# A change to a kernel

A Trainium2 kernel in raw Bass. Each change is traced through the code before it is run; then its result is given, and at the end why.

## The inputs

From the reference program:

~~~python
D_MODEL = 1024
BATCH = 1
SEQ = 256
DEPTH = 2
N_EVEN = (DEPTH + 1) // 2
N_ODD = DEPTH // 2
GLA_HEADS = 4
GLA_DK = 64
GLA_DV = 128
GLA_GATE_RANK = 16
GLA_GATE_TAU = 16.0
GLA_CHUNK = 64
DSA_HEADS = 4
DSA_HEAD_DIM = 128
IDX_HEADS = 8
IDX_DIM = 64
DSA_TOPK = 256
POOL_WINDOWS = (2, 4, 8, 16)
POOL_GROUPS = 4
POOL_CH = 128
SB_HEADS = 4
SB_HEAD_DIM = 128
BLOCK_Q = 128
ROPE_THETA = 10000.0
NORM_EPS = 1e-6
D_FF = ((8 * D_MODEL + 3 * 256 - 1) // (3 * 256)) * 256
AB_SPLITS = (GLA_HEADS * GLA_DK, GLA_HEADS * GLA_DK, GLA_HEADS * GLA_DV, GLA_GATE_RANK,
             GLA_HEADS * GLA_DV,
             DSA_HEADS * DSA_HEAD_DIM, DSA_HEADS * DSA_HEAD_DIM, DSA_HEADS * DSA_HEAD_DIM,
             IDX_HEADS * IDX_DIM, IDX_DIM, IDX_HEADS)
AB_IN = sum(AB_SPLITS)
D_MIX_AB = GLA_HEADS * GLA_DV + DSA_HEADS * DSA_HEAD_DIM
CD_SPLITS = (POOL_GROUPS * POOL_CH, SB_HEADS * SB_HEAD_DIM, SB_HEADS * SB_HEAD_DIM,
             SB_HEADS * SB_HEAD_DIM)
def setup_inputs(seed=0):
    out = dict(first_inputs(seed))
    for name, value in second_inputs(seed + 1).items():
        if name != "x":
            out[name + "_2"] = value
    return out
def setup_inputs(seed=0):
    import zlib
    import numpy as np
    out = dict(_drawn_inputs(seed))
    spreads = {}
    factors = {'gla_gate_b': 8.0,
     'dsa_q_norm': 5.413,
     'dsa_k_norm': 6.76,
     'sb_q_norm': 5.036,
     'sb_k_norm': 4.875,
     'lambda_q1_2': 6.035,
     'lambda_k1_2': 5.227,
     'lambda_q2_2': 2.91,
     'attn_subln_g_2': 4.968,
     'ffn_norm_g_2': 4.506,
     'final_norm_g_2': 2.716}
    for name, (base, spread) in spreads.items():
        noise = np.random.default_rng([zlib.crc32(name.encode()), seed]).standard_normal(out[name].shape)
        drawn = base * np.exp(spread * noise) if base else spread * noise
        out[name] = __import__('jax').numpy.asarray(drawn.astype(out[name].dtype))
    for name, factor in factors.items():
        out[name] = (out[name] * factor).astype(out[name].dtype)
    return out
~~~

## The kernel

This version passes the check below. Parts that the changes do not touch are left out, as marked.

~~~python
import math
import concourse.bass as bass
from concourse import mybir
from concourse.alu_op_type import AluOpType as ALU
F32 = mybir.dt.float32
F32R = mybir.dt.float32r
I32 = mybir.dt.int32
ACT = mybir.ActivationFunctionType
AX = mybir.AxisListType.X
T = 256
M = 16
L = T + M
D = 1024
KC = D // 128
FF = 2816
EPS = 1e-6
RING = 6
SLOT = 4096
# ... lines 19 to 33 left out
TILES = ((0, 128), (128, 128), (256, 16))
# ... lines 35 to 45 left out
def offsets(table):
    at, out = 0, {}
# ... lines 48 to 52 left out
TAIL, REST = 432, 98
# ... lines 54 to 82 left out
ADA_AT = {x: n for n, x in enumerate(ADAS)}
SPLIT = ("q2", "k2", "v2", "cx", "cc", "cb")
SPLIT_UNITS = [(name, z) for name in SPLIT for z in range(4)]
SPLIT_AT = {x: n for n, x in enumerate(SPLIT_UNITS)}
NSPLIT = 6
# ... lines 88 to 97 stand in the diff
        if i < 11:
            out += [("up", i, j, u) for j in range(2) for u in range(2)]
        if i:
# ... lines 101 to 106 left out
class Use:
    def __init__(self, t, full, n, taken, before, done):
        self.t, self.full, self.n, self.taken, self.before, self.done = t, full, n, taken, before, done
# ... lines 110 to 116 left out
class Banks:
    def __init__(self, nc):
        self.t = [nc.alloc_psum_tensor(f"P{i}", [128, 512], F32) for i in range(NBANK)]
        self.full = [nc.alloc_semaphore(f"full{i}") for i in range(NBANK)]
        self.taken = [nc.alloc_semaphore(f"taken{i}") for i in range(NBANK)]
        self.n_full, self.n_taken = [0] * NBANK, [0] * NBANK
        self.turn, self.held, self.uses = 0, {}, {}
    def take(self, key, takers=1, hold=False):
        while self.turn % NBANK in self.held.values():
            self.turn += 1
        i = self.turn % NBANK
        self.turn += 1
        before = self.n_taken[i]
        self.n_full[i] += 1
        self.n_taken[i] += takers
        if hold:
            self.held[key] = i
        assert key not in self.uses, key
        self.uses[key] = Use(self.t[i], self.full[i], self.n_full[i], self.taken[i], before, self.n_taken[i])
        return self.uses[key]
    def drop(self, key):
        del self.held[key]
    def __getitem__(self, key):
        return self.uses[key]
class Slot:
    def __init__(self, t, sem, n, prev, r=None):
        self.t, self.sem, self.n, self.prev, self.left, self.r = t, sem, n, prev, None, r
# ... lines 144 to 147 left out
class Ring:
    def __init__(self, nc):
        with nc.sbuf_tensor("RING_R", [128, RING, SLOT], F32R) as r:
            self.r = r
        self.t = nc.alloc_sbuf_tensor("RING_T", [128, RING, SLOT], F32)
        self.sems = [nc.alloc_semaphore(f"weights{i}") for i in range(RING)]
        self.slots, n, there = {}, [0] * RING, [None] * RING
        for j, key in enumerate(LOADS):
            i = j % RING
            n[i] += 64 if key in QUARTERS else 16
            there[i] = self.slots[key] = Slot(self.t[:, i, :], self.sems[i], n[i], there[i], self.r[:, i, :])
    def __getitem__(self, key):
        return self.slots[key]
class Scratch:
    def __init__(self, t):
        self.t, self.at = t, 0
    def take(self, *shape, at=None):
        n = math.prod(shape)
        o = self.at if at is None else at
        if at is None:
            self.at += n
        a = self.t[:, o:o + n]
        if len(shape) == 1:
            return a
        names = "abcd"[:len(shape)]
        spec = f"p ({' '.join(names)}) -> p {' '.join(names)}"
        return a.rearrange(spec, **{c: s for c, s in zip(names[1:], shape[1:])})
# ... lines 175 to 178 left out
SEMS = [
    "first_used", "vecs", "cols_in", "cond_in", "ones_in", "consts", "x", "pos", "narrow", "small", "gup", "later", "poolw", "ex0", "ex1", "ex2", "ex3", "ex4", "last0", "last1", "last2", "last3", "last4", "last5", "lastu0", "lastu1", "out",
    "czeros", "cols", "cond", "ada", "mod", "xr", "sa", "square", "squares", "ln", "rs", "hs", "hn",
    "angle", "trig", "g1one", "iwt", "gate_a", "gate_d", "decay_a", "decay_d", "cosm", "rope", "qeke", "kdqd", "atzero", "at", "relu", "score",
# ... lines 183 to 189 stand in the diff
    def __init__(self, nc, A, out):
        sbt = nc.alloc_sbuf_tensor
        self.A, self.out = A, out
        self.sem = {n: nc.alloc_semaphore(n) for n in SEMS}
        with nc.sbuf_tensor("TAIL", [128, TAIL + SLOT], F32) as t:
# ... lines 195 to 199 left out
        with nc.sbuf_tensor("CB_R", [128, D], F32R) as r:
# ... lines 201 to 203 left out
        self.RS = sbt("RS", [128, 4, L + REST], F32)[:, :, 0:L]
        n = max(KC * (L + SMALL) + LN, SLOT)
        with nc.sbuf_tensor("HWC_R", [128, n], F32R) as r:
            self.HWCR = r
        self.HWC = sbt("HWC", [128, n], F32)
        self.H = self.HWC[:, 0:KC * L].rearrange("p (k t) -> p k t", k=KC)
# ... lines 210 to 212 left out
        self.X = sbt("X", [128, KC, L], F32)
        self.ring = Ring(nc)
        self.banks = Banks(nc)
        self.unit_left, self.down_at = ({}, {}), {}
        with nc.sbuf_tensor("SCR0", [128, 21440], F32) as t:
# ... lines 218 to 220 left out
        self.ffn = []
        for i in (1, 3):
            with nc.sbuf_tensor(f"SCR{i}", [128, 2600], F32) as t:
                with nc.sbuf_tensor(f"SCF{i}", [128, 4096 + 5 * 2048 + 3072], F32R) as r:
                    self.ffn.append(FfnViews(Scratch(t), Scratch(r)))
            if i == 1:
# ... lines 227 to 238 stand in the diff
        places = (*self.ex.EX, self.TAIL, self.HWC[:, 0:SLOT])
        keys = (("g", 0, 3), ("u", 0, 3), ("d", 0, 2), ("d", 0, 1), ("d", 0, 3))
        self.first = {x: Slot(t, self.sem[f"ex{i}"], 16, None) for i, (x, t) in enumerate(zip(keys, places))}
        for x, p, i in zip(BESIDE, keys[3:5], (3, 4)):
            self.first[x] = Slot(places[i], self.sem[f"ex{i}"], 32, self.first[p])
    def cc(self, name, a=0, b=None):
        if name in LOFF:
            o, n = LOFF[name]
            return self.CL[:, o:o + n]
        o, n = COFF[name]
        return self.C[:, o + a:o + (n if b is None else b)]
    def vv(self, name, a=0, b=None):
        o, n = VOFF[name]
        return self.VC[:, o + a:o + (n if b is None else b)]
# ... lines 253 to 262 left out
class AbViews:
    def __init__(self, s):
# ... lines 265 to 271 left out
        self.bufs = [s.take(4, 512), s.take(4, 512)]
# ... lines 273 to 280 left out
        self.V = s.take(2, 512)
        self.AT = s.take(2, 4, 128)
# ... lines 283 to 299 left out
class FfnViews:
    def __init__(self, s, r):
        self.HH = r.take(2, KC, T)
        self.UN = r.take(NU, 2, 1024)
        self.HR = r.take(NHD, 2, T)
        self.HF = s.take(2, T)
        self.SG = s.take(4, T)
class CdViews:
    def __init__(self, s):
        self.MIX = s.take(KC, T)
        self.PW = s.take(4, 128)
        self.bufs = [s.take(4, 512), s.take(4, 512)]
        self.Q, self.K = s.take(4, T), s.take(4, T)
        self.V = s.take(2, 512)
        self.U, self.WA = s.take(4, L), s.take(4, L)
        self.Z, self.LB, self.AB = s.take(4, 384), s.take(4, 384), s.take(4, 384)
# ... lines 316 to 334 stand in the diff
        self.AFF, self.MSK, self.SV = s.take(3, 16), s.take(3, 16), s.take(3, 16)
        self.mx, self.sm = s.take(3), s.take(3)
        self.WK = s.take(6 + L)
        self.m8 = s.take(8)
        self.OH = s.take(3, E_N * CAP)
        assert 4 + KC * L <= s.at <= 2432, s.at
        s.at = 2432
        self.EX = [s.take(SLOT, at=s.at), s.take(SLOT, at=s.at + SLOT)]
        o = s.at + 2 * SLOT
        self.OG, self.OGT, self.Y = s.take(3, E_N * 64), s.take(8, L), s.take(2, D)
        assert s.at <= o, s.at
        s.at = o
        self.XF = s.take(2, D, at=s.at)
        self.FT = s.take(3, D)
        self.XG = [s.take(KC, (GATHERS[0][1] - GATHERS[0][0]) * CAP)]
        s.at = 14336
        self.EX.append(s.take(SLOT, at=s.at))
        self.XG += [s.take(KC, (b - a) * CAP) for a, b, _ in GATHERS[1:]]
        odd = s.take(16, CAP)
        self.XT = s.take(D, at=s.at)
        self.HT, self.SG = s.take(2, 512), s.take(2, 512)
        self.HD = [s.take(16, CAP), odd]
        self.ss, self.fr = s.take(2, 2), s.take(2, 4)
        assert s.at <= 21440, s.at
def pe_bank(nc, k, key, takers=1, hold=False):
    u = k.banks.take(key, takers, hold)
    if u.before:
        nc.tensor.wait_ge(u.taken, u.before)
    return u
def pe_busy(nc, k, u, n, cols=256):
    for _ in range(n):
        nc.tensor.matmul(u.t[:, 0:cols], k.cc("ones"), k.C[:, 0:cols], start=True, stop=True)
def pe_chunk(nc, k, key, wap, j, h, n, hn=None, busy=0):
    u = pe_bank(nc, k, key)
    pe_busy(nc, k, u, busy)
    for c in range(KC):
        if hn is not None:
            nc.tensor.wait_ge(k.sem["hn"], hn + c + 1)
        ins = nc.tensor.matmul(u.t[:, 0:n], wap[:, c, j * 128:(j + 1) * 128], h[:, c, :], start=c == 0, stop=c == KC - 1)
# ... lines 374 to 378 left out
        ins = nc.tensor.matmul(u.t[0:m, :], h[:, c, r:r + m], wap[:, c, :], start=c == 0, stop=c == KC - 1)
    ins.then_inc(u.full, 1)
    return u
class PeStat:
    def __init__(self, nc, k, name, c0):
        self.nc, self.k, self.name, self.c0, self.n, self.u = nc, k, name, c0, 0, None
    def upto(self, n):
        nc, k, c0 = self.nc, self.k, self.c0
        if self.u is None and n > 0:
            self.u = pe_bank(nc, k, ("rms", self.name), hold=True)
        while self.n < n:
            c = self.n
            nc.tensor.wait_ge(k.sem["square"], SQ[self.name] + c + 1)
            ins = nc.tensor.matmul(self.u.t[:, 0:L - c0], k.cc("ones"), k.H[:, c, c0:L], start=c == 0, stop=c == KC - 1)
            self.n += 1
            if self.n == KC:
                ins.then_inc(self.u.full, 1)
                k.banks.drop(("rms", self.name))
# ... lines 397 to 400 left out
    nc.tensor.matmul(u.t[:, 0:m], k.cc("ones"), squares, start=True, stop=True).then_inc(u.full, 1)
# ... lines 402 to 404 left out
def pe_out_stat(nc, k, name, c0):
    u = pe_bank(nc, k, ("rms", name))
    nc.tensor.wait_ge(k.sem["squares"], 6 * OUT_STATS.index(name) + 6)
    nc.tensor.matmul(u.t[:, 0:L - c0], k.cc("ones"), k.H[:, 0, c0:L], start=True, stop=False)
    nc.tensor.wait_ge(k.sem["square"], SQ[name] + KC)
    nc.tensor.matmul(u.t[:, 0:L - c0], k.cc("ones"), k.H[:, KC - 1, c0:L], start=False, stop=True).then_inc(u.full, 1)
# ... lines 411 to 417 left out
def pe_ab(nc, k):
    pe, s, v, P, ring = nc.tensor, k.sem, k.ab, k.banks, k.ring
    ones = k.cc("ones")
# ... lines 421 to 472 left out
        ins = pe.matmul(u.t[:, 256 * i:256 * i + 256], v.G1[0:17, i * 128:(i + 1) * 128], k.GUP[:, :], start=True, stop=True)
# ... lines 474 to 486 left out
        ins = pe.transpose(u.v(2, 8)[:, i, :], v.IWR[0:8, i * 128:(i + 1) * 128], k.cc("ident")[0:8, 0:8])
# ... lines 488 to 655 left out
def pe_ffn(nc, k, layer):
    pe, s, v, P = nc.tensor, k.sem, k.ffn[layer], k.banks
# ... lines 658 to 670 left out
    def gate_up_first():
        uses = [pe_bank(nc, k, ("gu", layer, j)) for j in range(2)]
# ... lines 673 to 692 left out
    def gate_up(i):
        for j in range(2):
            u = pe_bank(nc, k, ("gu", layer, 2 * i + j))
            for z in range(2):
                n, uh, ul = unit()
                o = u.t[:, z * T:(z + 1) * T]
                for c in range(KC):
                    wh, wl = uh[:, c * 128:(c + 1) * 128], ul[:, c * 128:(c + 1) * 128]
                    pe.matmul(o, wh, v.HH[:, 0, c, :], start=c == 0, stop=False)
                    pe.matmul(o, wh, v.HH[:, 1, c, :], start=False, stop=False)
                    ins = pe.matmul(o, wl, v.HH[:, 0, c, :], start=False, stop=c == KC - 1)
                if z == 0:
                    alone(ins, n)
# ... lines 706 to 712 stand in the diff
            n, uh, ul = unit()
            pe.wait_ge(s["hid"], base_f + f + 1)
            for m in range(8):
                o = bb[m // 2].t[:, (m % 2) * T:(m % 2 + 1) * T]
                wh, wl = uh[:, m * 128:(m + 1) * 128], ul[:, m * 128:(m + 1) * 128]
                pe.matmul(o, wh, v.HR[:, f % NHD, 0, :], start=f == 0 and m % 2 == 0, stop=False, skip_group_check=True)
                pe.matmul(o, wh, v.HR[:, f % NHD, 1, :], start=False, stop=False, skip_group_check=True)
# ... lines 720 to 726 stand in the diff
    gate_up_first()
    for i in range(1, 11):
# ... lines 729 to 737 stand in the diff
        w = ring[name]
        if j == 0:
            pe.wait_ge(w.sem, w.n)
        u = pe_chunk(nc, k, (name, j), w.v(KC, 512), j, k.HX, T, hn, 8 if hn else 0)
# ... lines 742 to 756 left out
    for hd in range(4):
        u = pe_bank(nc, k, ("z", hd))
        pe.matmul(u.t[:, 0:256], v.K[:, hd, 0:128], v.Q[:, hd, :], start=True, stop=True)
        pe.matmul(u.t[:, 256:384], v.K[:, hd, 128:256], v.Q[:, hd, 128:256], start=True, stop=True).then_inc(u.full, 1)
# ... lines 761 to 764 left out
    after = k.cc("after")
# ... lines 766 to 784 left out
    for g in range(4):
        u = pe_bank(nc, k, ("pooled", g))
        pe.matmul(u.t[:, 0:T], v.PW[:, g, :], v.W4[g][:, g, M:L], start=True, stop=True).then_inc(u.full, 1)
    for i in range(4):
        pe.wait_ge(P["values", i].taken, P["values", i].done)
        pe.wait_ge(P["pooled", i].taken, P["pooled", i].done)
    pe_out_proj(nc, k, "cd", [("cdo", 0), ("cdo", 1)], v.MIX, T)
# ... lines 792 to 813 stand in the diff
                    pe.wait_ge(s["dhl"], c + 1)
                ins = pe.matmul(u.t[:, 0:L], uh[:, c * 128:(c + 1) * 128], v.HL[:, c, :], start=False, stop=c == KC - 1)
# ... lines 816 to 830 left out
    def rope(name, src, j):
        u = pe_bank(nc, k, ("rope", name, j))
        pe.wait_ge(P[name, j].taken, P[name, j].done)
        pe.matmul(u.t[:, 0:L], k.cc("rot64"), src[:, j, :], start=True, stop=True).then_inc(u.full, 1)
# ... lines 835 to 860 left out
    def attend(hd):
        pe.wait_ge(s["drope"], 4 + hd + 1)
# ... lines 863 to 867 left out
    def turn_p(hd):
        P0 = v.PB[hd % 2][0]
        for j, (kr, km) in enumerate(TILES):
            u = pe_bank(nc, k, ("turn", hd, j))
            for i, (r, m) in enumerate(TILES):
                if j == 0:
                    pe.wait_ge(s["asoft"], 12 * hd + 4 * i + 4)
                ins = pe.transpose(u.t[0:km, r:r + m], P0[0:m, i, kr:kr + km], k.cc("ident")[0:m, 0:m])
            ins.then_inc(u.full, 1)
    def pv(hd):
# ... lines 878 to 881 left out
        if hd == 0:
            for j in range(3):
                t = P["v2", j]
                pe.wait_ge(t.taken, t.done)
        for j, (kr, km) in enumerate(TILES):
            ins = pe.matmul(u.t[:, 0:L], v.V[0:km, j, hd * 128:(hd + 1) * 128], v.AT[0:km, hd % 2, j, :], start=j == 0, stop=j == 2)
# ... lines 888 to 893 stand in the diff
    attend(0)
    rows(1)
# ... lines 896 to 922 left out
    pe.wait_ge(s["onorm"], 4)
# ... lines 924 to 928 left out
def pe_experts(nc, k):
    pe, s, v, P, ring = nc.tensor, k.sem, k.ex, k.banks, k.ring
    ident, ones = k.cc("ident"), k.cc("ones")
# ... lines 932 to 934 left out
    for c in range(KC):
        pe.wait_ge(s["hn"], HN["ffn2"] + c + 1)
        ins = pe.matmul(u.t[0:16, 0:L], k.WS[:, c, :], k.H[:, c, :], start=c == 0, stop=c == KC - 1)
# ... lines 938 to 942 left out
        ins = pe.transpose(u.v(3, 16)[0:m, i, :], v.LG[0:16, r:r + m], ident[0:16, 0:16])
# ... lines 944 to 955 left out
        ins = pe.transpose(u.t[0:16, r:r + m], v.AFF[0:m, i, :], ident[0:m, 0:m])
# ... lines 957 to 963 left out
        ins = pe.transpose(u.v(3, 16)[0:m, i, :], v.WK[0:16, 6 + r:6 + r + m], ident[0:16, 0:16])
# ... lines 965 to 1117 left out
def act_out(nc, u, dst, src, f=ACT.Copy, **kw):
    nc.scalar.wait_ge(u.full, u.n)
    nc.scalar.activation(dst, src, f, **kw).then_inc(u.taken, 1)
def act_rms(nc, k, name, ps, n, a):
    i, s, u = RMS_AT[name], k.sem, k.banks["rms", name]
# ... lines 1123 to 1125 left out
    nc.scalar.activation(a, a, ACT.Exp, scale=-0.5).then_inc(s["ln"], 1)
def act_stat(nc, k, name, c0):
    act_rms(nc, k, name, k.banks["rms", name].t[:, 0:L - c0], D, k.RS[:, 2, 0:L - c0])
def act_head(nc, k, name, m):
    act_rms(nc, k, name, k.banks["rms", name].t[:, :], 128, m[:, 3, :])
def act_square(nc, k, c0, c, u=None, n=None):
    if u is not None:
        nc.scalar.wait_ge(u.taken, u.done if n is None else n)
    nc.scalar.activation(k.H[:, c, c0:L], k.X[:, c, c0:L], ACT.Square).then_inc(k.sem["square"], 1)
# ... lines 1135 to 1139 left out
        nc.scalar.activation(h, h, ACT.Identity, bias=k.shift(layer, 0)[:, c:c + 1]).then_inc(k.sem["hn"], 1)
def act_ab(nc, k, high):
    act, s, v, P = nc.scalar, k.sem, k.ab, k.banks
# ... lines 1143 to 1167 left out
    act.activation(v.GT, v.GT, ACT.Exp, scale=-1.0).then_inc(s["gate_a"], 1)
# ... lines 1169 to 1179 left out
    def chunk(name, j, dst, scale=1.0):
# ... lines 1181 to 1188 left out
    act.activation(v.E2, v.E1, ACT.Exp, scale=-1.0).then_inc(s["decay_a"], 1)
# ... lines 1190 to 1200 left out
    def relu(i, grp):
        nk = 128 * (i + 1)
        turn = {(1, 0): 0, (1, 1): 1, (0, 0): 2, (0, 1): 3}[i, grp]
# ... lines 1204 to 1218 left out
    def square(buf, src):
# ... lines 1220 to 1272 left out
class ActHigh:
    def __init__(self, nc, k, layer):
        self.nc, self.k, self.layer, self.n = nc, k, layer, 0
    def upto(self, n):
        nc, k, layer = self.nc, self.k, self.layer
        v = k.ffn[layer]
        while self.n < min(n, NUNIT):
            kind, i, j, z = UNITS[self.n]
            w, o = k.ring[kind, layer, i], v.UN[:, self.n % NU, 0, :]
            if (j, z) == (0, 0):
                nc.scalar.wait_ge(w.sem, w.n)
            if self.n >= NU:
                nc.scalar.wait_ge(*k.unit_left[layer][self.n - NU])
            if kind == "up":
                nc.scalar.activation(o.rearrange("p (k n) -> p k n", k=KC), w.up()[:, :, z, j * 128:(j + 1) * 128],
                                     ACT.Copy).then_inc(k.sem["hi"], 1)
            else:
                nc.scalar.activation(o, w.v(2, 1024)[:, j, :], ACT.Copy).then_inc(k.sem["hi"], 1)
            self.n += 1
class ActSplit:
    def __init__(self, nc, k):
        self.nc, self.k, self.n = nc, k, 0
    def upto(self, n):
        nc, k = self.nc, self.k
        while self.n < n:
            name, z = SPLIT_UNITS[self.n]
            w = k.ring[name]
            if z == 0:
                nc.scalar.wait_ge(w.sem, w.n)
            if self.n >= NSPLIT:
                nc.scalar.wait_ge(*k.split_left[self.n - NSPLIT])
            nc.scalar.activation(k.split_hi[self.n % NSPLIT], w.t[:, z * 1024:(z + 1) * 1024], ACT.Copy).then_inc(k.sem["split_hi"], 1)
            self.n += 1
def act_ffn(nc, k, layer, high, split):
    act, s, v, P = nc.scalar, k.sem, k.ffn[layer], k.banks
# ... lines 1308 to 1310 left out
    for c in range(KC):
        act.wait_ge(s["hs"], HS[name] + c + 1)
        act.activation(v.HH[:, 0, c, :], k.H[:, c, M:L], ACT.Identity, bias=k.shift(layer, 1)[:, c:c + 1]).then_inc(s["hh"], 1)
    act_table(nc, SET_SILU)
    used = 0
    for i in range(12):
# ... lines 1317 to 1330 left out
        if i:
            for j in range(2):
                high.upto(used + 1)
                used += 1
                if i < 11 or j == 0:
                    high.upto(used + NU - 1)
# ... lines 1337 to 1345 stand in the diff
    act_shift(nc, k, "mix1", 1)
    def chunk(name, j, dst):
        act_out(nc, P[name, j], dst, P[name, j].t[:, 0:T])
    def square(buf, src):
        act.activation(v.bufs[buf][:, 0, :], src, ACT.Square).then_inc(s["nsq"], 1)
# ... lines 1351 to 1370 left out
    for hd in range(4):
        u = P["z", hd]
        act.wait_ge(u.full, u.n)
        act.activation(v.Z[:, hd, :], u.t[:, 0:384], ACT.Copy, scale=128.0 ** -0.5).then_inc(s["sabs"], 1)
        act.activation(v.AB[:, hd, :], u.t[:, 0:384], ACT.Abs, scale=128.0 ** -0.5).then_inc(u.taken, 1)
        act.wait_ge(u.taken, u.done)
        act.activation(v.AB[:, hd, :], v.AB[:, hd, :], ACT.Exp, scale=-1.0).then_inc(s["sabs"], 1)
# ... lines 1378 to 1386 left out
    for hd in range(4):
        act_out(nc, P["values", hd], v.MIX[:, 4 + hd, :], P["values", hd].t[:, 0:T])
    for g in range(4):
        act_out(nc, P["pooled", g], v.MIX[:, g, :], P["pooled", g].t[:, 0:T], scale=k.vv("pool_scale", g, g + 1))
    high.upto(NU)
    for c in range(KC):
# ... lines 1393 to 1408 stand in the diff
            act.wait_ge(t.full, t.n)
        for i, (r, m) in enumerate(TILES):
            act.wait_ge(s["amax"], 9 * hd + 3 * i + 3)
            for z in range(2):
                u = P["qk", hd, i, z]
                act.activation(v.PB[hd % 2][z][0:m, i, :], u.t[0:m, 0:L], ACT.Exp, scale=0.125, bias=v.mx[hd][0:m, i, z:z + 1],
# ... lines 1415 to 1421 left out
    def pv(hd):
# ... lines 1423 to 1425 left out
        if hd >= 2:
            act.wait_ge(s["onorm"], hd - 1)
        act.activation(v.bufs[hd % 2][:, 0, 0:L], v.OT[:, hd, :], ACT.Square).then_inc(s["osq"], 1)
    def subln(hd):
        act_rms(nc, k, f"sl{hd}", P["rms", f"sl{hd}"].t[:, 0:L], 128, v.bufs[hd % 2][:, 3, 0:L])
    for j in range(4):
        chunk("q2", j, v.Q[:, j, :])
        split.upto(NSPLIT + j + 1)
# ... lines 1434 to 1439 stand in the diff
    rows(2)
    split.upto(16)
    attend(1)
    split.upto(17)
    chunk("cx", 0, v.CX[:, 0, :])
# ... lines 1445 to 1448 left out
    act.wait_ge(s["drope"], 7)
# ... lines 1450 to 1458 left out
    act.wait_ge(s["drope"], 8)
# ... lines 1460 to 1472 left out
def act_experts(nc, k):
    act, s, v, P = nc.scalar, k.sem, k.ex, k.banks
# ... lines 1475 to 1521 left out
    def squares(i, half):
# ... lines 1523 to 1530 left out
        act.activation(a, a, ACT.Exp, scale=-0.5).then_inc(s["fin_root"], 1)
# ... lines 1532 to 1535 left out
        act.activation(x, x, ACT.Identity, scale=v.fr[:, i, 3:4]).then_inc(s["final_a"], 1)
# ... lines 1537 to 1553 left out
    i, s, u = RMS_AT[name], k.sem, k.banks["rms", name]
# ... lines 1555 to 1557 left out
    nc.vector.tensor_tensor(r, a, a, ALU.mult).then_inc(s["rs"], 1)
def dve_rms_end(nc, k, name, r, v, a):
    i, s, u = RMS_AT[name], k.sem, k.banks["rms", name]
    nc.vector.wait_ge(u.taken, u.done)
    nc.vector.wait_ge(s["rs"], 3 * i + 1)
    nc.vector.scalar_tensor_tensor(out=v, in0=v, scalar=-0.5, in1=r, op0=ALU.mult, op1=ALU.mult).then_inc(s["rs"], 1)
    nc.vector.wait_ge(s["rs"], 3 * i + 2)
    nc.vector.scalar_tensor_tensor(out=r, in0=v, scalar=1.5, in1=a, op0=ALU.add, op1=ALU.mult).then_inc(s["rs"], 1)
# ... lines 1566 to 1568 left out
def rms_done(name):
    return 3 * RMS_AT[name] + 3
def dve_stat(nc, k, name, c0):
    n = L - c0
    dve_rms(nc, k, name, k.banks["rms", name].t[:, 0:n], D, k.RS[:, 0, 0:n], k.RS[:, 1, 0:n], k.RS[:, 2, 0:n])
# ... lines 1574 to 1580 left out
        nc.vector.wait_ge(k.sem["rs"], rms_done(n))
# ... lines 1582 to 1586 left out
def dve_rope(nc, k, key, dst, tmp, sinv, cos_n, sem, cos_sem):
# ... lines 1588 to 1592 left out
    nc.vector.tensor_tensor(dst, dst, tmp, ALU.add).then_inc(k.sem[sem], 1)
def dve_ada_sums(nc, k, n):
    layer, i = ADAS[n]
# ... lines 1596 to 1599 left out
    for g in range(4):
        src = w.v(4, D)[:, g, :]
        nc.vector.scalar_tensor_tensor(out=src, in0=src, scalar=1.0, in1=k.CB[:, :], op0=ALU.mult, op1=ALU.mult,
                                       accum_out=k.MOD[:, layer, 4 * i + g:4 * i + g + 1]).then_inc(k.sem["ada"], 1)
def dve_mod(nc, k, n):
    layer, i = ADAS[n]
    o, m = layer * 48 + i * 4, k.MOD[:, layer, i * 4:i * 4 + 4]
    nc.vector.wait_ge(k.sem["ada"], 4 * (n + 1))
    nc.vector.tensor_tensor(m, m, k.vv("ada_b", o, o + 4), ALU.add).then_inc(k.sem["mod"], 1)
# ... lines 1609 to 1614 left out
def dve_adjusted(nc, k, layer, part):
    nc.vector.wait_ge(k.sem["mod"], max(ADA_AT[layer, 6 * part + 2], ADA_AT[layer, 6 * part + 3]) + 1)
    w = k.vv("ffn_norm" if part else "mix_norm", layer * 8, layer * 8 + 8)
    nc.vector.scalar_tensor_tensor(out=k.SA[:, 2 * layer + part, :], in0=k.MOD[:, layer, 24 * part + 8:24 * part + 16], scalar=1.0,
                                   in1=w, op0=ALU.add, op1=ALU.mult).then_inc(k.sem["sa"], 1)
    nc.vector.wait_ge(k.sem["sa"], sa_done(layer, part))
def dve_scaled(nc, k, name, sa):
    nc.vector.wait_ge(k.sem["rs"], rms_done(name))
# ... lines 1623 to 1625 left out
def dve_normed(nc, k, name, c0, weight):
    nc.vector.wait_ge(k.sem["rs"], rms_done(name))
    for c in range(KC):
        nc.vector.scalar_tensor_tensor(out=k.H[:, c, c0:L], in0=k.X[:, c, c0:L], scalar=weight[:, c:c + 1], in1=k.RS[:, 0, 0:L - c0],
                                       op0=ALU.mult, op1=ALU.mult).then_inc(k.sem["hn"], 1)
def dve_residual(nc, k, u, ps, c, c0, gate):
    xs = k.X[:, c, c0:L]
    if gate is None:
# ... lines 1634 to 1650 stand in the diff
    def ada_out(n, i):
        u = P["ada", i]
        dve.wait_ge(u.full, u.n)
        dve.tensor_copy(v.EA[n % 2], u.t[:, :]).then_inc(u.taken, 1)
    def mod(i):
        u = P["ada_t", i]
        dve.wait_ge(u.full, u.n)
        dve.tensor_tensor(k.MOD[:, 0, 4 * i:4 * i + 4], u.t[:, 0:4], k.vv("ada_b", 4 * i, 4 * i + 4), ALU.add).then_inc(u.taken, 1)
    def adjusted(h):
# ... lines 1660 to 1662 left out
        dve.scalar_tensor_tensor(out=k.SA[:, 0, a:b], in0=k.MOD[:, 0, 8 + a:8 + b], scalar=1.0, in1=k.vv("mix_norm", a, b),
                                 op0=ALU.add, op1=ALU.mult).then_inc(s["sa"], 1)
    def by_roots(h):
        for c in range(4 * h, 4 * h + 4):
            dve.tensor_tensor(k.H[:, c, M:L], k.X[:, c, M:L], k.RS[:, 0, 0:T], ALU.mult).then_inc(s["xr"], 1)
    ada_out(0, 2)
    dve.wait_ge(s["rs"], rms_done("mix0"))
# ... lines 1670 to 1684 left out
    dve.tensor_scalar(kk, an, 1.0 / (2 * math.pi), MAGIC, ALU.mult, ALU.add).then_inc(s["angle"], 1)
    dve.wait_ge(s["angle"], 4)
    dve.tensor_scalar(kk, kk, -MAGIC, None, ALU.add).then_inc(s["angle"], 1)
    rest = 2 * math.pi
    for i in range(4):
# ... lines 1690 to 1693 left out
        dve.scalar_tensor_tensor(out=an, in0=kk, scalar=-part, in1=an, op0=ALU.mult, op1=ALU.add).then_inc(s["angle"], 1)
# ... lines 1695 to 1740 left out
    at = [0]
# ... lines 1742 to 1828 left out
class DveLow:
    def __init__(self, nc, k, layer):
        self.nc, self.k, self.layer, self.n = nc, k, layer, 0
    def upto(self, n):
        nc, k, layer = self.nc, self.k, self.layer
        v = k.ffn[layer]
        while self.n < min(n, NUNIT):
            kind, i, j, z = UNITS[self.n]
            w, hi, lo = k.ring[kind, layer, i], v.UN[:, self.n % NU, 0, :], v.UN[:, self.n % NU, 1, :]
            nc.vector.wait_ge(k.sem["hi"], layer * NUNIT + self.n + 1)
            if kind == "up":
                hi, lo = (x.rearrange("p (k n) -> p k n", k=KC) for x in (hi, lo))
                nc.vector.tensor_tensor(lo, w.up()[:, :, z, j * 128:(j + 1) * 128], hi.bitcast(F32), ALU.subtract).then_inc(k.sem["lo"], 1)
            else:
                nc.vector.tensor_tensor(lo, w.v(2, 1024)[:, j, :], hi.bitcast(F32), ALU.subtract).then_inc(k.sem["lo"], 1)
            self.n += 1
            w.left = (k.sem["lo"], layer * NUNIT + self.n)
class DveSplit:
    def __init__(self, nc, k):
        self.nc, self.k, self.n = nc, k, 0
    def upto(self, n):
        nc, k = self.nc, self.k
        while self.n < n:
            name, z = SPLIT_UNITS[self.n]
            w, a, b = k.ring[name], z * 1024, (z + 1) * 1024
            nc.vector.wait_ge(k.sem["split_hi"], self.n + 1)
            nc.vector.tensor_tensor(w.r[:, a:b], w.t[:, a:b], k.split_hi[self.n % NSPLIT].bitcast(F32),
                                    ALU.subtract).then_inc(k.sem["split_lo"], 1)
            self.n += 1
def dve_ffn(nc, k, layer, low, split):
    dve, s, v, P = nc.vector, k.sem, k.ffn[layer], k.banks
# ... lines 1860 to 1910 left out
def dve_cd(nc, k, low):
    dve, s, v, P = nc.vector, k.sem, k.cd, k.banks
# ... lines 1913 to 1921 left out
    for hd in range(4):
        dve.wait_ge(s["sabs"], 3 * hd + 3)
        dve.scalar_tensor_tensor(out=v.LB[:, hd, :], in0=v.Z[:, hd, :], scalar=0.0, in1=v.AB[:, hd, :], op0=ALU.min,
                                 op1=ALU.subtract).then_inc(s["lsig"], 1)
        dve.wait_ge(s["lsig"], 4 * hd + 1)
        dve.tensor_tensor(v.Z[:, hd, :], v.LB[:, hd, :], v.Z[:, hd, :], ALU.subtract).then_inc(s["lsig"], 1)
# ... lines 1928 to 1930 left out
    for hd in range(4):
        u = P["stick", hd]
        dve.wait_ge(u.full, u.n)
        dve.tensor_tensor(v.LB[:, hd, :], u.t[:, 0:384], v.LB[:, hd, :], ALU.add).then_inc(u.taken, 1)
# ... lines 1935 to 1937 left out
    dve.wait_ge(s["later"], 16)
# ... lines 1939 to 1943 left out
    for g in range(4):
# ... lines 1945 to 1947 left out
        dve.tensor_tensor(v.W4[g][:, g:4, M:L], prev[:, g:4, M:L], prev[:, g:4, M - o:L - o], ALU.add).then_inc(s["pool"], 1)
        prev = v.W4[g]
    dve.wait_ge(s["pool"], 4)
    for g in range(4):
# ... lines 1952 to 1954 left out
        dve.tensor_tensor(x, x, v.U[:, g, M:L], ALU.subtract).then_inc(s["pool"], 1)
    dve_ada(nc, k, 1, 8, 9)
    low.upto(NU)
    dve.wait_ge(s["mod"], ADA_AT[1, 5] + 1)
    dve_out_proj(nc, k, "cd", T, M, k.gate(1, 0), "ffn1")
# ... lines 1960 to 1984 stand in the diff
        mx, sm = v.mx[hd], v.sm[hd]
        P0, P1 = v.PB[hd % 2]
        for i, (r, m) in enumerate(TILES):
            for z in range(2):
                u = P["qk", hd, i, z]
                dve.wait_ge(u.full, u.n)
                dve.tensor_reduce(mx[0:m, i, z:z + 1], u.t[0:m, 0:L], AX, ALU.max, negate=True).then_inc(s["amax"], 1)
            dve.wait_ge(s["amax"], 9 * hd + 3 * i + 2)
            dve.tensor_scalar(mx[0:m, i, :], mx[0:m, i, :], 0.125, None, ALU.mult).then_inc(s["amax"], 1)
        for i, (r, m) in enumerate(TILES):
# ... lines 1995 to 1997 left out
            dve.reciprocal(sm[0:m, i, :], sm[0:m, i, :]).then_inc(s["asoft"], 1)
            dve.wait_ge(s["asoft"], n + 1)
            if n == 0:
                dve.wait_ge(s["lam_d"], 3)
            dve.tensor_tensor(sm[0:m, i, 1:2], sm[0:m, i, 1:2], LM[0:m, 0:1], ALU.mult).then_inc(s["asoft"], 1)
            dve.wait_ge(s["asoft"], n + 2)
            dve.tensor_scalar(P1[0:m, i, :], P1[0:m, i, :], sm[0:m, i, 1:2], None, ALU.mult).then_inc(s["asoft"], 1)
            dve.wait_ge(s["asoft"], n + 3)
            dve.scalar_tensor_tensor(out=P0[0:m, i, :], in0=P0[0:m, i, :], scalar=sm[0:m, i, 0:1], in1=P1[0:m, i, :],
                                     op0=ALU.mult, op1=ALU.subtract).then_inc(s["asoft"], 1)
    def subln(hd):
# ... lines 2009 to 2011 left out
        dve.tensor_scalar(o, o, k.vv("subln"), 1.0 - LAM0, ALU.mult, ALU.mult).then_inc(s["osub"], 1)
        dve.wait_ge(s["osub"], hd + 1)
        dve.wait_ge(s["rs"], rms_done(f"sl{hd}"))
        dve.tensor_tensor(v.MIX[:, hd, :], o, m[:, 1, 0:L], ALU.mult).then_inc(s["onorm"], 1)
# ... lines 2016 to 2038 stand in the diff
    rope("q2", v.Q, 1, 2)
    split.upto(9)
    rope("q2", v.Q, 2, 3)
    rope("q2", v.Q, 3, 4)
# ... lines 2043 to 2077 left out
def dve_experts(nc, k):
    dve, s, v, P = nc.vector, k.sem, k.ex, k.banks
# ... lines 2080 to 2209 left out
def vector_program(nc, k):
    low, split = [DveLow(nc, k, layer) for layer in range(2)], DveSplit(nc, k)
# ... lines 2212 to 2217 left out
def pool_cos(nc, k, dst, src, cosv, sem):
    nc.gpsimd.tensor_tensor(dst, src, cosv, ALU.mult).then_inc(k.sem[sem], 1)
def pool_ab(nc, k):
    pool, s, v, P = nc.gpsimd, k.sem, k.ab, k.banks
# ... lines 2222 to 2240 left out
    pool.memset(v.AT.rearrange("p a b c -> p (a b c)"), 0.0).then_inc(s["atzero"], 1)
# ... lines 2242 to 2249 left out
def pool_cd(nc, k):
    pool, s, v, P = nc.gpsimd, k.sem, k.cd, k.banks
    pool.wait_ge(P["rms", "mix1"].full, P["rms", "mix1"].n)
    pool.memset(v.U[:, :, 0:M], 0.0).then_inc(s["uzero"], 1)
    for x in v.W4:
# ... lines 2255 to 2268 stand in the diff
    pool.wait_ge(P["rms", "ffn2"].full, P["rms", "ffn2"].n)
    pool.memset(v.WK[0:16, 0:6], 2.0).then_inc(s["wkzero"], 1)
# ... lines 2271 to 2286 left out
def sp_weight(nc, k, key, src):
# ... lines 2288 to 2290 left out
    nc.sync.dma_start(w.t[:, 0:src.shape[1]], src).then_inc(w.sem, 16)
def sync_program(nc, k):
    sp, s, A, P = nc.sync, k.sem, k.A, k.banks
# ... lines 2294 to 2296 left out
    def ffn(layer):
# ... lines 2298 to 2304 left out
    sp.dma_start(k.X[:, :, :], A["xt"].rearrange("p (k t) -> p k t", k=KC)).then_inc(s["x"], 16)
# ... lines 2306 to 2461 left out
def kernel(**inputs):
# ... lines 2463 to 2483 left out
    lam = np.zeros((128, 4), np.float32)
# ... lines 2485 to 2526 left out
~~~

## The check

Each version is built for the chip and then run in the instruction-level simulator with its race detector on. The run must end, and the outputs must be finite and agree with the reference within bounds. A version can fail by a data race, a semaphore race, a deadlock, NaN or inf, wrong values, a read of memory that it has not written, or a refusal by the build. The simulator fills memory that was never written with NaN and refuses most reads of bytes that still belong to an earlier tile.

## Change 1, to the kernel above

~~~diff
--- before.py
+++ after.py
@@ -88,10 +88,10 @@
 RMS = ["mix0", "dq0", "dq1", "go0", "go1", "dk0", "dk1", "ffn0", "mix1", "sq0", "sq1", "sk0", "sk1", "ffn1", "mix2"]
 RMS += ["sl0", "sl1", "sl2", "sl3", "ffn2"]
 RMS_AT = {x: n for n, x in enumerate(RMS)}
-OUT_STATS = ["ffn0", "ffn1", "ffn2"]
+OUT_STATS = ["ffn0", "ffn1", "mix2", "ffn2"]
 SQ = {"mix0": 0, "ffn0": 8, "mix1": 16, "ffn1": 24, "mix2": 32, "ffn2": 40}
 HS = {"ffn0": 0, "mix1": 8, "ffn1": 16}
-HN = {"mix0": 0, "mix1": 8, "mix2": 16, "ffn2": 24}
+HN = {"mix0": 0, "mix1": 8, "ffn2": 16}
 def ffn_units():
     out = []
     for i in range(12):
@@ -183,7 +183,7 @@
     "topk", "state", "ot", "nsq", "norm", "logit", "soft", "softmax", "silu_g", "mix",
     "hh", "hl", "hi", "lo", "unit", "silu", "hidhi", "hid",
     "uzero", "sabs", "sexp", "lsig", "stick", "pzero", "pool",
-    "split_hi", "split_lo", "dhh", "dhl", "lam_d", "lam_a", "dcos", "drope", "amax", "aexp", "asoft", "osq", "osub", "onorm", "czero", "conv",
+    "split_hi", "split_lo", "dhh", "dhl", "rooted", "rooted_t", "cxs", "lam_d", "lam_a", "dcos", "drope", "amax", "aexp", "asoft", "osq", "osub", "onorm", "czero", "conv",
     "wkzero", "rmax", "rexp", "raff", "rtop", "rmask", "rank", "onehot", "ogzero", "og", "yzero", "esilu", "edown", "fin_in", "fin_sq", "fin_rs", "fin_root", "weighed", "final_d", "final_a",
 ]
 class Kit:
@@ -227,12 +227,14 @@
                 with nc.sbuf_tensor("SCR2", [128, 21400], F32) as t:
                     self.cd = CdViews(Scratch(t))
         with nc.sbuf_tensor("SCR4", [128, 2600], F32) as t:
-            with nc.sbuf_tensor("SCF4", [128, 4096 + KC * L], F32R) as r:
-                with nc.sbuf_tensor("SCG4", [128, 21440 - 2600 - 4096 - KC * L], F32) as q:
-                    self.diff = DiffViews(Scratch(t), Scratch(r), Scratch(q))
+            with nc.sbuf_tensor("SCF4", [128, 4096], F32R) as r:
+                with nc.sbuf_tensor("SCA4", [128, 2048], F32) as a:
+                    with nc.sbuf_tensor("SCH4", [128, 2 * KC * L], F32R) as h:
+                        with nc.sbuf_tensor("SCG4", [128, 21440 - 2600 - 6144 - 2 * KC * L], F32) as q:
+                            self.diff = DiffViews(Scratch(t), Scratch(r), Scratch(a), Scratch(h), Scratch(q), self.H)
+        self.COSR, self.SINR, self.RS2 = (self.RS[:, i, :] for i in (1, 2, 3))
         o = KC * (L + SMALL) + LOFF["rcnt"][0]
         self.split_hi = [self.diff.UH[:, i, :] for i in range(4)] + [self.HWCR[:, o:o + 1024], self.CBR[:, :]]
-        self.diff.HL = self.HWCR[:, 0:KC * L].rearrange("p (k t) -> p k t", k=KC)
         self.split_left = {}
         with nc.sbuf_tensor("SCR5", [128, 21440], F32) as t:
             self.ex = ExpertViews(Scratch(t))
@@ -316,19 +318,20 @@
         self.W4 = [self.WA, s.take(4, L), s.take(4, L), s.take(4, L)]
         assert s.at <= 21400, s.at
 class DiffViews:
-    def __init__(self, t, r, s):
-        self.LM = t.take(4)
+    def __init__(self, t, r, a, p, s, h):
+        self.LM, self.RT = t.take(4), t.take(3)
         self.MIX = t.take(KC, L)
         self.OT, self.CX = self.MIX[:, 0:4, :], self.MIX[:, 4:8, :]
         self.mx, self.sm = [t.take(3, 2) for _ in range(4)], [t.take(3, 2) for _ in range(4)]
-        self.UH, self.HH = r.take(4, 1024), r.take(KC, L)
+        self.UH = r.take(4, 1024)
+        self.AT = a.take(2, 3, L)
+        self.HH, self.HL = p.take(KC, L), p.take(KC, L)
         self.bufs = [s.take(4, L), s.take(4, L)]
-        self.Q, self.K = s.take(4, L), s.take(4, L)
+        self.Q, self.K = h[:, 0:4, :], h[:, 4:8, :]
         self.V = s.take(3, 512)
         self.PB = [(s.take(3, L), s.take(3, L)) for _ in range(2)]
-        self.AT = s.take(2, 3, L)
         self.U = s.take(4, L + 2)
-        assert t.at <= 2600 and s.at <= 21440 - 2600 - 4096 - KC * L, (t.at, s.at)
+        assert t.at <= 2600 and s.at <= 21440 - 2600 - 6144 - 2 * KC * L, (t.at, s.at)
 class ExpertViews:
     def __init__(self, s):
         self.LG = s.take(L)
@@ -706,7 +709,7 @@
             ins.then_inc(u.full, 1)
             left[n] = (u.full, u.n)
     bb = [pe_bank(nc, k, ("ffn", layer, i), takers=2, hold=True) for i in range(4)]
-    stat = PeStat(nc, k, ("mix1", "mix2")[layer], M if layer == 0 else 0)
+    stat = PeStat(nc, k, "mix1", M)
     def down(i):
         for j in range(2):
             f = 2 * i + j
@@ -720,7 +723,8 @@
                 ins = pe.matmul(o, wl, v.HR[:, f % NHD, 0, :], start=False, stop=f == 21, skip_group_check=True)
                 if f == 21 and m % 2:
                     ins.then_inc(bb[m // 2].full, 1)
-                    stat.upto(m - 1)
+                    if layer == 0:
+                        stat.upto(m - 1)
             if f < 21:
                 alone(ins, n)
                 k.down_at[layer, f] = left[n][1]
@@ -729,9 +733,10 @@
         gate_up(i)
         down(i - 1)
     down(10)
-    for i in range(4):
-        P.drop(("ffn", layer, i))
-    stat.upto(KC)
+    if layer == 0:
+        for i in range(4):
+            P.drop(("ffn", layer, i))
+        stat.upto(KC)
 def pe_cd(nc, k):
     pe, s, v, P, ring = nc.tensor, k.sem, k.cd, k.banks, k.ring
     def chunk(name, j, hn=None):
@@ -792,22 +797,32 @@
     pe_out_stat(nc, k, "ffn1", M)
 def pe_diff(nc, k):
     pe, s, v, P, ring = nc.tensor, k.sem, k.diff, k.banks, k.ring
-    u = pe_bank(nc, k, "lam")
-    pe.wait_ge(s["lam_d"], 2)
-    pe.matmul(u.t[:, 0:2], k.cc("ones"), v.LM[:, 0:2], start=True, stop=True).then_inc(u.full, 1)
+    def lam():
+        u = pe_bank(nc, k, "lam")
+        pe.wait_ge(s["lam_d"], 2)
+        pe.matmul(u.t[:, 0:2], k.cc("ones"), v.LM[:, 0:2], start=True, stop=True).then_inc(u.full, 1)
+    def roots_turned():
+        u = pe_bank(nc, k, "rt")
+        pe.wait_ge(s["rs"], rms_done("mix2"))
+        for i, (r, m) in enumerate(TILES):
+            ins = pe.matmul(u.t[0:m, i:i + 1], k.RS[0:1, 0, r:r + m], k.cc("ones")[0:1, 0:1], start=True, stop=True)
+        ins.then_inc(u.full, 1)
     def parts(name, z):
         n = SPLIT_AT[name, z]
         pe.wait_ge(s["split_lo"], n + 1)
         return k.split_hi[n % NSPLIT], ring[name].r[:, z * 1024:(z + 1) * 1024]
     def first():
         uses = [pe_bank(nc, k, ("q2", j)) for j in range(4)]
+        for i in range(4):
+            P.drop(("ffn", 1, i))
         units = [parts("q2", j) for j in range(4)]
-        pe_busy(nc, k, uses[0], 8)
         for c in range(KC):
             pe.wait_ge(s["dhh"], c + 1)
             for u, (uh, ul) in zip(uses, units):
                 pe.matmul(u.t[:, 0:L], uh[:, c * 128:(c + 1) * 128], v.HH[:, c, :], start=c == 0, stop=False)
                 pe.matmul(u.t[:, 0:L], ul[:, c * 128:(c + 1) * 128], v.HH[:, c, :], start=False, stop=False)
+        pe_out_stat(nc, k, "mix2", 0)
+        lam()
         for j, (u, (uh, ul)) in enumerate(zip(uses, units)):
             for c in range(KC):
                 if j == 0:
@@ -888,6 +903,7 @@
         ins.then_inc(u.full, 1)
     def subln(hd):
         pe_norm(nc, k, f"sl{hd}", v.bufs[hd % 2][:, 0, 0:L], "osq", hd + 1)
+    roots_turned()
     rows(0)
     rope("k2", v.K, 2)
     rope("k2", v.K, 3)
@@ -1337,9 +1353,22 @@
                 if i == 11 and j == 1:
                     if layer:
                         split.upto(NSPLIT)
-                    for c in range(KC):
-                        u = P["ffn", layer, c // 2]
-                        act_square(nc, k, (M, 0)[layer], c, u, u.done - 1 + c % 2)
+                        act_gained(nc, k)
+                    else:
+                        for c in range(KC):
+                            u = P["ffn", layer, c // 2]
+                            act_square(nc, k, M, c, u, u.done - 1 + c % 2)
+def act_gained(nc, k):
+    act, s, v, P = nc.scalar, k.sem, k.diff, k.banks
+    def gained(c):
+        u = P["ffn", 1, c // 2]
+        act.wait_ge(u.taken, u.done - 1 + c % 2)
+        act.activation(v.HH[:, c, :], k.X[:, c, :], ACT.Copy, scale=k.vv("mix2", c, c + 1)).then_inc(s["dhh"], 1)
+    for c in range(KC + 2):
+        if c < KC:
+            gained(c)
+        if c >= 2:
+            act_square(nc, k, 0, c - 2)
 def act_cd(nc, k, high):
     act, s, v, P = nc.scalar, k.sem, k.cd, k.banks
     act_stat(nc, k, "mix1", M)
@@ -1393,16 +1422,13 @@
         act_square(nc, k, M, c, P["cd", "out", c])
 def act_diff(nc, k, split):
     act, s, v, P = nc.scalar, k.sem, k.diff, k.banks
+    act_stat(nc, k, "mix2", 0)
     act_out(nc, P["lam"], v.LM[:, 2:4], P["lam"].t[:, 0:2], ACT.Exp)
-    act_stat(nc, k, "mix2", 0)
-    for c in range(KC):
-        act.wait_ge(s["hn"], HN["mix2"] + c + 1)
-        act.activation(v.HH[:, c, :], k.H[:, c, :], ACT.Copy).then_inc(s["dhh"], 1)
     def chunk(name, j, dst):
         act_out(nc, P[name, j], dst, P[name, j].t[:, 0:L])
     def rows(i):
         r, m = TILES[i]
-        act_out(nc, P["v2", i], v.V[0:m, i, :], P["v2", i].t[0:m, :])
+        act_out(nc, P["v2", i], v.V[0:m, i, :], P["v2", i].t[0:m, :], scale=v.RT[0:m, i:i + 1])
     def attend(hd):
         if hd >= 2:
             t = P["turn", hd - 2, 2]
@@ -1434,6 +1460,12 @@
     for j in range(4):
         chunk("k2", j, v.K[:, j, :])
         split.upto(NSPLIT + j + 5)
+    u = P["rt"]
+    act.wait_ge(u.full, u.n)
+    act.activation(v.RT[:, 0:2], u.t[:, 0:2], ACT.Copy).then_inc(s["rooted_t"], 1)
+    act.activation(v.RT[0:16, 2:3], u.t[0:16, 2:3], ACT.Copy).then_inc(u.taken, 1)
+    act.wait_ge(s["rooted_t"], 1)
+    act.wait_ge(u.taken, u.done)
     rows(0)
     attend(0)
     rows(1)
@@ -1634,17 +1666,19 @@
         nc.vector.tensor_tensor(xs, ps, xs, ALU.add).then_inc(u.taken, 1)
     else:
         nc.vector.scalar_tensor_tensor(out=xs, in0=ps, scalar=gate[:, c:c + 1], in1=xs, op0=ALU.mult, op1=ALU.add).then_inc(u.taken, 1)
+def dve_squares(nc, k, stat, c, c0):
+    s, done = k.sem, 6 * OUT_STATS.index(stat)
+    nc.vector.wait_ge(s["square"], SQ[stat] + c)
+    if c > 2:
+        nc.vector.wait_ge(s["squares"], done + c - 2)
+    nc.vector.tensor_tensor(k.H[:, 0, c0:L], k.H[:, 0, c0:L], k.H[:, c - 1, c0:L], ALU.add).then_inc(s["squares"], 1)
 def dve_out_proj(nc, k, name, n, c0, gate, stat):
-    s, done = k.sem, 6 * OUT_STATS.index(stat)
     for c in range(KC):
         u = k.banks[name, "out", c]
         nc.vector.wait_ge(u.full, u.n)
         dve_residual(nc, k, u, u.t[:, 0:n], c, c0, gate)
         if c >= 2:
-            nc.vector.wait_ge(s["square"], SQ[stat] + c)
-            if c > 2:
-                nc.vector.wait_ge(s["squares"], done + c - 2)
-            nc.vector.tensor_tensor(k.H[:, 0, c0:L], k.H[:, 0, c0:L], k.H[:, c - 1, c0:L], ALU.add).then_inc(s["squares"], 1)
+            dve_squares(nc, k, stat, c, c0)
 def dve_ab(nc, k, low):
     dve, s, v, P = nc.vector, k.sem, k.ab, k.banks
     dve_stat(nc, k, "mix0", M)
@@ -1960,25 +1994,38 @@
 def dve_diff(nc, k, split):
     dve, s, v, P = nc.vector, k.sem, k.diff, k.banks
     LM = v.LM
-    dve.wait_ge(P["rms", "mix2"].full, P["rms", "mix2"].n)
+    def low(c):
+        u = P["ffn", 1, c // 2]
+        dve.wait_ge(u.taken, u.done - 1 + c % 2)
+        dve.wait_ge(s["dhh"], c + 1)
+        dve.scalar_tensor_tensor(out=v.HL[:, c, :], in0=k.X[:, c, :], scalar=k.vv("mix2", c, c + 1), in1=v.HH[:, c, :].bitcast(F32),
+                                 op0=ALU.mult, op1=ALU.subtract).then_inc(s["dhl"], 1)
+    for c in range(4):
+        low(c)
     dve.tensor_tensor(LM[:, 0:1], k.vv("lam", 0, 1), k.vv("lam", 1, 2), ALU.mult).then_inc(s["lam_d"], 1)
     dve.tensor_tensor(LM[:, 1:2], k.vv("lam", 2, 3), k.vv("lam", 3, 4), ALU.mult).then_inc(s["lam_d"], 1)
+    for c in range(2, KC):
+        dve_squares(nc, k, "mix2", c, 0)
+    for c in range(4, KC):
+        low(c)
+    dve_stat(nc, k, "mix2", 0)
+    dve.wait_ge(s["later"], 16)
+    dve.wait_ge(s["rs"], rms_done("mix2"))
+    roots = k.RS[:, 0, :]
+    dve.tensor_tensor(k.COSR, k.cc("cos2"), roots, ALU.mult).then_inc(s["rooted"], 1)
+    dve.tensor_tensor(k.SINR, k.cc("sin2"), roots, ALU.mult).then_inc(s["rooted"], 1)
+    dve.tensor_tensor(k.RS2, roots, roots, ALU.mult).then_inc(s["rooted"], 1)
     u = P["lam"]
     dve.wait_ge(u.taken, u.done)
     dve.scalar_tensor_tensor(out=LM[:, 0:1], in0=LM[:, 2:3], scalar=LAM0, in1=LM[:, 3:4], op0=ALU.add, op1=ALU.subtract).then_inc(s["lam_d"], 1)
-    dve_stat(nc, k, "mix2", 0)
-    dve_normed(nc, k, "mix2", 0, k.vv("mix2"))
-    for c in range(KC):
-        dve.wait_ge(s["dhh"], c + 1)
-        dve.tensor_tensor(v.HL[:, c, :], k.H[:, c, :], v.HH[:, c, :].bitcast(F32), ALU.subtract).then_inc(s["dhl"], 1)
-    sin = k.cc("sin2")
-    dve.wait_ge(s["later"], 16)
     def rope(name, src, j, n):
         u = P["rope", name, j]
         tmp = v.bufs[j % 2][:, 0, 0:L]
         dve.wait_ge(u.full, u.n)
         dve.wait_ge(s["dcos"], n)
-        dve.tensor_tensor(src[:, j, :], u.t[:, 0:L], sin, ALU.mult).then_inc(u.taken, 1)
+        if n == 1:
+            dve.wait_ge(s["rooted"], 2)
+        dve.tensor_tensor(src[:, j, :], u.t[:, 0:L], k.SINR, ALU.mult).then_inc(u.taken, 1)
         dve.wait_ge(u.taken, u.done)
         dve.tensor_tensor(src[:, j, :], src[:, j, :], tmp, ALU.add).then_inc(s["drope"], 1)
     def attend(hd):
@@ -2016,23 +2063,29 @@
     cv = k.vv("conv").rearrange("p (j c) -> p j c", c=4)
     def gated(j):
         u, t = P["cc", j], P["cx", j]
-        dve.wait_ge(u.full, u.n)
         dve.wait_ge(t.taken, t.done)
         if j == 0:
+            dve.wait_ge(s["rooted"], 3)
+        dve.tensor_tensor(v.CX[:, j, :], v.CX[:, j, :], k.RS2, ALU.mult).then_inc(s["cxs"], 1)
+        dve.wait_ge(u.full, u.n)
+        if j == 0:
             dve.wait_ge(s["czero"], 1)
+        dve.wait_ge(s["cxs"], j + 1)
         dve.tensor_tensor(v.U[:, j, 1:L + 1], u.t[:, 0:L], v.CX[:, j, :], ALU.mult).then_inc(u.taken, 1)
     def convolve(j):
         u = P["cc", j]
         dve.wait_ge(u.taken, u.done)
         dve.tensor_scalar(v.CX[:, j, :], v.U[:, j, 0:L], cv[:, 0, j:j + 1], None, ALU.mult).then_inc(s["conv"], 1)
         for t in (1, 2):
-            dve.wait_ge(s["conv"], 3 * j + t)
+            dve.wait_ge(s["conv"], 4 * j + t)
             dve.scalar_tensor_tensor(out=v.CX[:, j, :], in0=v.U[:, j, t:L + t], scalar=cv[:, t, j:j + 1], in1=v.CX[:, j, :],
                                      op0=ALU.mult, op1=ALU.add).then_inc(s["conv"], 1)
+        dve.wait_ge(s["conv"], 4 * j + 3)
+        dve.tensor_tensor(v.CX[:, j, :], v.CX[:, j, :], k.RS[:, 0, :], ALU.mult).then_inc(s["conv"], 1)
     def convolved(j):
         u = P["cb", j]
         dve.wait_ge(u.full, u.n)
-        dve.wait_ge(s["conv"], 3 * j + 3)
+        dve.wait_ge(s["conv"], 4 * j + 4)
         dve.tensor_tensor(v.MIX[:, 4 + j, :], u.t[:, 0:L], v.CX[:, j, :], ALU.mult).then_inc(u.taken, 1)
     split.upto(8)
     rope("q2", v.Q, 0, 1)
@@ -2255,14 +2308,13 @@
         pool.memset(x[:, :, 0:M], 0.0).then_inc(s["pzero"], 1)
 def pool_diff(nc, k):
     pool, s, v, P = nc.gpsimd, k.sem, k.diff, k.banks
-    pool.wait_ge(s["later"], 16)
-    pool.wait_ge(P["rms", "mix2"].full, P["rms", "mix2"].n)
+    pool.wait_ge(s["rooted"], 1)
     for n, (name, src) in enumerate((("q2", v.Q), ("k2", v.K))):
         for j in range(4):
             pool.wait_ge(P[name, j].taken, P[name, j].done)
             if 4 * n + j >= 2:
                 pool.wait_ge(s["drope"], 4 * n + j - 1)
-            pool_cos(nc, k, v.bufs[j % 2][:, 0, 0:L], src[:, j, :], k.cc("cos2"), "dcos")
+            pool_cos(nc, k, v.bufs[j % 2][:, 0, 0:L], src[:, j, :], k.COSR, "dcos")
     pool.memset(v.U[:, :, :], 0.0).then_inc(s["czero"], 1)
 def pool_experts(nc, k):
     pool, s, v, P = nc.gpsimd, k.sem, k.ex, k.banks
~~~

### Trace

1. The hunks, in order.
   - `OUT_STATS` gains "mix2", and `HN["ffn2"]` becomes 16.
   - Semaphores `rooted`, `rooted_t` and `cxs` are added.
   - The diff scratch is cut into t, UH, AT, HH/HL and the rest. Q and K move onto `k.H`. `COSR`, `SINR`, `RS2` sit on RS rows 1 to 3.
   - `pe_ffn`: for layer 1 there is no PeStat, and the four ("ffn",1,i) banks stay held on return.
   - `pe_diff`: lam becomes a function and `roots_turned` is new. `first` takes four q2 banks, drops the ffn banks, then calls `pe_out_stat` and `lam` between its two passes.
   - ACT: `act_gained` writes HH and squares. The root scales V through RT.
   - DVE: `dve_squares` is factored out, `low(c)` writes HL, and cos, sin and the squared roots are formed. Convolution has four increments per j.
   - Pool waits on `rooted` and reads COSR.

2. Space. t holds 4+3+2176+24+24 = 2231 floats of 2600. AT needs 1632 of 2048. HH and HL need 2·2176 = 4352, exactly SCH4. SCG4 has 21440−2600−6144−4352 = 8344; bufs 2176, V 1536, PB 3264 and U 1096 make 8072. Everything fits in the same 21440.

3. Does early HH/HL writing hit live FFN units? UN begins at 2600+4096 = 6696, with 2048 floats a slot. AT starts at 6696, HH covers 8744..10920, HL 10920..13096, so HH and HL lie in slots 1 to 3. There are 11·4+22 = 66 units, so with five slots unit 65 (f=21) is in slot 0 and unit 64 in slot 4. `gained(0)` waits `u.taken` of ffn bank 0, which follows that bank's `full` increment at f=21. The Trainium skill (the TensorE page) states that MATMULs complete in program order, so units 61 to 64 have been consumed. Only slot 0 may still be read, and it lies under AT, which is written much later. Closed.

4. Counts. `dve_squares` for mix2 uses done = 12 and six increments, c=2..7; `pe_out_stat` waits 6·2+6 = 18. ffn2 then uses 18 to 24. `hn` loses mix2's eight, matching 16. Convolution: waits 4j+1, 4j+2, 4j+3, and `convolved` waits 4j+4. `cxs` reaches j+1. All consistent.

5. Do Q writes to H[:, j] overtake readers of the squares? ACT's q2 copy waits q2 `full`, incremented in the low pass, after the out_stat matmuls on PE. Those wait on `squares` 18 and `square` SQ+8. So every square is read first. Ordered, provided that PE gets past out_stat.

6. Does PE get past out_stat? Bank allocation is round robin: `while self.turn % NBANK in self.held.values(): self.turn += 1`, and `before = self.n_taken[i]`. Take NBANK = 8, since PSUM has eight 2 KiB banks. In layer 1, `bb` holds four consecutive banks b..b+3 from wherever the turn stands (no other hold survives in the printed lines). The free ones are b+4..b+7.

7. The "gu" takes: `gate_up_first` takes two, then `for i in range(1, 11)` takes two each, 22 in all. First trip: b+4, b+5, then b+6, b+7; next lap b+4 again, the held four being skipped. 22 mod 4 = 2, so the last two, gu 20 and 21, land on b+4 and b+5. The turn is at b+6. Before the change PeStat would have taken this b+6 for mix2; now nothing in layer 1 does.

8. `first`: `uses = [pe_bank(nc, k, ("q2", j)) for j in range(4)]` runs while the ffn banks are still held, since layer 1 does not drop them in `pe_ffn`. The takes are b+6, b+7, then the held four are skipped, then b+4, b+5. The turn points at b+6 again. Only then `P.drop(("ffn", 1, i))`; dropping frees b..b+3 but does not move the turn.

9. `pe_out_stat(nc, k, "mix2", 0)` calls `pe_bank`, which takes the bank at the turn: b+6, the bank of ("q2", 0). `take` for q2 had already done `self.n_taken[i] += takers`, so `before` includes q2[0]'s one taker. PE therefore issues `wait_ge(u.taken, u.before)`, requiring that q2[0] has been copied out.

10. Who increments that? ACT, by `chunk("q2", 0, ...)` through `act_out`, after `wait_ge(u.full, u.n)`. That `full` belongs to the low pass `for j, (u, (uh, ul)) in enumerate(zip(uses, units))`, which stands after `pe_out_stat` and `lam()` in PE's program; the first pass has no increment and no `stop=True`. So PE waits for a copy whose source PE would finish only later. In addition ACT now begins `act_diff` with `act_stat(nc, k, "mix2", 0)`, waiting for the out_stat's own `full`. Both sides are stuck on every schedule.

11. Could other facts shift the residue? A bank count below eight would leave fewer than four free, and a later q2 take would itself wait on q2[0]. An extra bank take inside the left-out lines of `pe_ffn` (658 to 670, 673 to 692) would move the turn, but the printed keys give exactly 22 gu uses. `pe_busy` uses a bank already taken. The starting value of the turn does not matter, as b cancels.

12. Remaining places. `roots_turned` waits `rms_done("mix2")`, and ACT waits both RT increments before `rows(0)`; sound. `lam_d` is ordered 2, then the product, then 3. The expert buffers EX[1] and EX[2] now lie over other diff buffers (EX[2] over part of bufs[1]); the deciding waits in `sync_program` are left out, so nothing is concluded.

13. Weighing: the counts, aliases and space that can be followed close. The bank rotation sends the mix2 statistic to the bank of the unfinished q2[0], so PE waits on ACT while ACT waits on PE. This is certain on every schedule, given the printed takes, and comes before any possible overlap with expert loads. The forecast is a deadlock, at the take of ("rms", "mix2").

Verdict before the run: it deadlocks (chance of passing: 10 in 100).

### Result

The version deadlocked.

~~~text
DeadlockException: Deadlock detected!
simulate(): machine quiescent with 15 timeline(s) still parked — deadlock:
  Core 0: ACT waits for PE, PE waits for ACT.
  Core 0: ACT is stuck at I-8929 (Activation, kernel.py:1140): full6 (Sem232) is 22 and must be >= 24. PE I-4531 (Matmult, kernel.py:413) would add 1, but comes 2 instructions after I-4528, where PE is stuck; 40 more inst
~~~

## Trying a fix

Steps 7 to 10 found this. The message's `full6`, 22 where 24 is needed, is the bank they call b+6, so b is 0: ("q2", 0) would bring 23, the mix2 statistic 24. PE I-4531 would add 1 but stands behind I-4528. The four q2 banks must stay held until the statistic and `lam` have taken theirs.

~~~diff
--- before.py
+++ after.py
@@ -813,5 +813,5 @@
         return k.split_hi[n % NSPLIT], ring[name].r[:, z * 1024:(z + 1) * 1024]
     def first():
-        uses = [pe_bank(nc, k, ("q2", j)) for j in range(4)]
+        uses = [pe_bank(nc, k, ("q2", j), hold=True) for j in range(4)]
         for i in range(4):
             P.drop(("ffn", 1, i))
@@ -824,4 +824,6 @@
         pe_out_stat(nc, k, "mix2", 0)
         lam()
+        for j in range(4):
+            P.drop(("q2", j))
         for j, (u, (uh, ul)) in enumerate(zip(uses, units)):
             for c in range(KC):
~~~

With banks 4 to 7 held and 0 to 3 dropped, the statistic takes bank 0 and `lam` bank 1; both wait only for residual reads already due. Then the q2 banks are dropped, and the third take after `lam` reuses ("q2", 2), whose sum is complete by then. No count or space changes. The main risk is the moved scratch: an expert load into EX[2] may now meet bufs[1], and its wait is left out. Chance of passing: 77 in 100.

The patched version passed the check.

The run confirms the cure in the simulator (the patched version was not run on a chip): the cycle is gone and the feared expert-load overlap raised no race. No wait is added and no part of the change is given up. "The four q2 banks must stay held" is too strong: the turn stands at ("q2", 0), so holding ("q2", 0) and ("q2", 1) would already send the statistic and `lam` to freed banks.

## Why change 1 failed

The deciding rule is in the code: a reused bank waits for its earlier takers, and `P.drop` frees banks without moving `turn`. The kernel before the change took no bank between the q2 takes and their finish.

A chip would likely hang too (not run): the semaphore waits form a cycle. The Trainium skill's page on hangs lists unsatisfiable waits as a cause.

The trace in hindsight. The forecast was right, by the true cause. Steps 7 to 10 decided it.

Step 6 rests on a guess, "Take NBANK = 8", since the constant is left out. Step 11 dismisses left-out parts of `pe_ffn` on the printed keys. The runs fit both without printing either. Step 3 relies on left-out lines for the order of the units.

The doubt in step 12 about EX[1] and EX[2] is settled for the simulator, where the patched version passed with the same buffers; for the chip it is not run.

To carry over. When a change takes another PSUM bank from a rotating allocator between opening a group and finishing it, or moves a release of held banks, run the turn by hand and check that the new take's wait does not need a copy whose matmuls the same engine issues later.
